# A change to a kernel

A Trainium2 kernel in Tile. Each change is traced through the code before it is run; then its result is given, and at the end why.

## The inputs

From the reference program:

~~~python
D_MODEL = 1024
BATCH = 1
SEQ = 256
DEPTH = 2
GRID_W = 64
CTX_LEN = 256
HEAD_DIM = 64
ROPE_THETA = 10000.0
A_HEADS = 8
A_KV_HEADS = 2
Q_BLOCK = 128
NA_HEADS = 8
NA_WIN_R = 8
NA_WIN_C = 16
ML_HEADS = 4
ML_HEAD_DIM = 128
ML_CHUNK = 64
N_BRANCH = 3
BRANCH_W = 512
N_GROUPS = 4
EXPERTS_PER_GROUP = 8
N_EXPERTS = N_GROUPS * EXPERTS_PER_GROUP
TOP_K = 2
D_EXPERT = 256
EPS = 1e-6
NEG_INF = -1e30
IN_SPLITS = (
    A_HEADS * HEAD_DIM, A_KV_HEADS * HEAD_DIM, A_KV_HEADS * HEAD_DIM,
    NA_HEADS * HEAD_DIM, NA_HEADS * HEAD_DIM, NA_HEADS * HEAD_DIM,
    ML_HEADS * ML_HEAD_DIM, ML_HEADS * ML_HEAD_DIM, ML_HEADS * ML_HEAD_DIM, ML_HEADS * ML_HEAD_DIM,
    2 * 2 * ML_HEADS,
    N_BRANCH * D_MODEL,
)
IN_WIDTH = sum(IN_SPLITS)
kernel_name = 'hybrid_gqa_natten_mlstm_hmoe_dit'
_drawn_inputs = setup_inputs
def setup_inputs(seed: int = 0) -> dict:
    key = jax.random.key(seed)
    ks = jax.random.split(key, 24)
    f32 = jnp.float32
    nrm = lambda k, shape, s: jax.random.normal(k, shape, f32) * s
    b_ml_i = nrm(ks[11], (DEPTH, 2, ML_HEADS), 0.1)
    b_ml_f = 3.0 + 3.0 * jax.random.uniform(ks[12], (DEPTH, 2, ML_HEADS), f32)
    return {
        'x': nrm(ks[0], (BATCH, SEQ, D_MODEL), 1.0),
        'c': nrm(ks[1], (BATCH, D_MODEL), 1.0),
        'ctx': nrm(ks[2], (BATCH, CTX_LEN, D_MODEL), 1.0),
        'c_ctx': nrm(ks[3], (D_MODEL,), 1.0),
        'w_mod': nrm(ks[4], (DEPTH, D_MODEL, 6 * D_MODEL), 0.5 * D_MODEL ** -0.5),
        'b_mod': nrm(ks[5], (DEPTH, 6 * D_MODEL), 0.02),
        'g_norm': 1.0 + nrm(ks[6], (DEPTH, 2, D_MODEL), 0.02),
        'w_in': nrm(ks[7], (DEPTH, D_MODEL, IN_WIDTH), D_MODEL ** -0.5),
        'b_merge': nrm(ks[8], (DEPTH, N_BRANCH, D_MODEL), 0.02),
        'g_qk': 1.0 + nrm(ks[9], (DEPTH, 4, HEAD_DIM), 0.02),
        'rpb': nrm(ks[10], (DEPTH, NA_HEADS, 2 * NA_WIN_R - 1, 2 * NA_WIN_C - 1), 0.1),
        'b_mlstm': jnp.stack([b_ml_i, b_ml_f], axis=2),
        'g_ml': 1.0 + nrm(ks[13], (DEPTH, ML_HEADS * ML_HEAD_DIM), 0.02),
        'w_branch': nrm(ks[14], (DEPTH, N_BRANCH, BRANCH_W, D_MODEL), BRANCH_W ** -0.5),
        'w_out': nrm(ks[15], (DEPTH, D_MODEL, D_MODEL), D_MODEL ** -0.5),
        'w_group': nrm(ks[16], (DEPTH, D_MODEL, N_GROUPS), D_MODEL ** -0.5),
        'b_group': nrm(ks[17], (DEPTH, N_GROUPS), 0.01),
        'w_router': nrm(ks[18], (DEPTH, D_MODEL, N_EXPERTS), D_MODEL ** -0.5),
        'b_router': nrm(ks[19], (DEPTH, N_EXPERTS), 0.01),
        'w_gate_up': nrm(ks[20], (DEPTH, N_EXPERTS, D_MODEL, 2 * D_EXPERT), D_MODEL ** -0.5),
        'w_down': nrm(ks[21], (DEPTH, N_EXPERTS, D_EXPERT, D_MODEL), D_EXPERT ** -0.5),
    }
def setup_inputs(seed=0):
    import zlib
    import numpy as np
    out = dict(_drawn_inputs(seed))
    spreads = {}
    factors = {'g_norm': 3.071,
     'b_merge': 8.0,
     'g_qk': 8.0,
     'rpb': 8.0,
     'g_ml': 8.0,
     'b_group': 8.0,
     'b_router': 7.69}
    for name, (base, spread) in spreads.items():
        noise = np.random.default_rng([zlib.crc32(name.encode()), seed]).standard_normal(out[name].shape)
        drawn = base * np.exp(spread * noise) if base else spread * noise
        out[name] = jnp.asarray(drawn.astype(out[name].dtype))
    for name, factor in factors.items():
        out[name] = (out[name] * factor).astype(out[name].dtype)
    return out
~~~

## The kernel

This version passes the check below. Parts that the changes do not touch are left out, as marked.

~~~python
from contextlib import ExitStack
import numpy as np
import concourse.bass as bass
import concourse.tile as tile
from concourse import mybir
from concourse._compat import with_exitstack
from concourse.masks import make_identity
F32 = mybir.dt.float32
F32R = mybir.dt.float32r
BF16 = mybir.dt.bfloat16
I32 = mybir.dt.int32
AF = mybir.ActivationFunctionType
ALU = mybir.AluOpType
AX = mybir.AxisListType
PSUM = bass.MemoryType.PSUM
DEPTH = 2
D = 1024
LAT = 256
CTX = 256
N = LAT + CTX
KT = D // 128
EPS = 1e-6
# ... lines 23 to 29 stand in the diff
    def __init__(self, tiles, per):
        self.tiles, self.per = tiles, per
    def __getitem__(self, k):
        return self.tiles[k // self.per][:, k % self.per]
@with_exitstack
def tile_backbone(ctx: ExitStack, tc: tile.TileContext, T, out):
    nc = tc.nc
    const = ctx.enter_context(tc.tile_pool(name="const", bufs=1))
    slab = ctx.enter_context(tc.tile_pool(name="slab", bufs=1))
    wp = ctx.enter_context(tc.tile_pool(name="wp", bufs=1))
    tp = ctx.enter_context(tc.tile_pool(name="tp", bufs=1))
    ps = ctx.enter_context(tc.tile_pool(name="ps", bufs=1, space=PSUM))
    cnt = [0]
# ... lines 43 to 49 stand in the diff
        t = slab.tile([128, 2048], dtype, tag=tag, name=nm(tag), bufs=SB[tag])
        v = t[:, :n]
        if len(shape) == 2:
            v = v.rearrange("p (a b) -> p a b", b=shape[1])
        elif len(shape) == 3:
            v = v.rearrange("p (a b c) -> p a b c", b=shape[1], c=shape[2])
        return v
    def t2(shape, dtype=F32, tag="t2", bufs=4):
        return tp.tile([128] + list(shape), dtype, tag=tag, name=nm(tag), bufs=bufs)
    def bank(tag, bufs):
        return ps.tile([128, 512], F32, tag=tag, name=nm(tag), bufs=bufs)
    def pmm():
        return bank("mm", 4)
    def pat():
        return bank("at", 2)
    def ptr():
        return bank("tr", 1)
    def transposed(dst, src, use=None):
        dst, src = (x if isinstance(x, list) else [x] for x in (dst, src))
        q, c = ptr(), 0
        n = dst[0].shape[1]
        for x in src:
# ... lines 72 to 78 left out
    def pao():
        return bank("ao", 1)
    def a2(shape, dtype=F32):
        return t2(shape, dtype, tag="a2", bufs=4)
    stream = ["p"]
    def small(shape, dtype=F32, tag=None, bufs=1):
        n = int(np.prod(shape))
        w = max(n, 8)
        if tag is None:
            if n <= 8:
                tag, bufs, w = "s1" + stream[0], (12 if stream[0] == "p" else 2), 8
            else:
                tag, bufs, w = "sm" + stream[0], (7 if stream[0] == "p" else 4), 32
        t = tp.tile([128, w], dtype, tag=tag, name=nm(tag), bufs=bufs)
        v = t[:, :n]
        if len(shape) == 2:
            v = v.rearrange("p (a b) -> p a b", b=shape[1])
        elif len(shape) == 3:
            v = v.rearrange("p (a b c) -> p a b c", b=shape[1], c=shape[2])
        return v
    ctile = {}
    def cst(name, shape, dtype=F32):
# ... lines 101 to 103 left out
    ident = cst("ident", [128])
# ... lines 105 to 107 left out
    def load(name, shape, src, eng=None):
        t = cst(name, shape)
        (eng or nc.gpsimd).dma_start(t, src)
        return t
    cT = load("cT", [KT, 2], T["cT"], nc.sync)
    bmod = load("bmod", [DEPTH, 48], T["bmod"], nc.sync)
    gnorm = load("gnorm", [DEPTH, 2, KT], T["gnorm"], nc.sync)
    X = [None]
    def load_x(src, tag, nt, eng=nc.scalar):
        X[0] = slabs(tag, nt)
        n = X[0].per
        for i, t in enumerate(X[0].tiles):
            eng.dma_start(t, src[:, n * i:n * i + n, :nt])
    bmerge = load("bmerge", [DEPTH, 3, KT], T["bmerge"])
    gml = load("gml", [DEPTH, 4], T["gml"])
    gqkT = load("gqkT", [DEPTH, 4], T["gqkT"])
    bml = load("bml", [DEPTH, 16], T["bml"].partition_broadcast(128))
    cmask = load("cmask", [64], T["cmask"])
    mmask = cst("mmask", [2, 2, 256], BF16)
    nc.gpsimd.dma_start(mmask, T["mmask"])
    tri = t2([4, 128], tag="t2")
# ... lines 129 to 135 stand in the diff
        out=before, in0=iota8.unsqueeze(1).to_broadcast([128, 8, 8]), in1=iota8.unsqueeze(2).to_broadcast([128, 8, 8]),
        op=ALU.is_lt)
    iota32 = load("iota32", [32], T["iota32"])
    iotap = load("iotap", [1], T["iotap"])
    id32 = cst("id32", [32], F32R)
    nc.vector.tensor_copy(id32, tri[:, 2, 0:32])
    tribs = cst("tribs", [128], BF16)
    nc.vector.tensor_copy(tribs, tri[:, 3])
    onesb = cst("onesb", [128], BF16)
    nc.vector.memset(onesb, 1.0)
    powm = cst("powm", [8])
    nc.vector.memset(powm, -0.5)
    hbm = cst("hbm", [DEPTH, 3, KT])
    nc.vector.tensor_scalar(hbm, bmerge, 0.5, None, op0=ALU.mult)
    hgml = cst("hgml", [DEPTH, 4])
# ... lines 151 to 153 left out
    th = small([KT, 2])
    nc.scalar.activation(th, cT, AF.Tanh, bias=0.0, scale=0.5)
    c2 = small([KT, 2])
    nc.vector.scalar_tensor_tensor(c2, th, 1.0, cT, op0=ALU.add, op1=ALU.mult)
    nc.vector.tensor_scalar(cpad[:, 0:16].rearrange("p (k v) -> p k v", v=2), c2, 0.5, None, op0=ALU.mult)
    WB = 3
    def wraw(src, shape):
        t = wp.tile([128, 2048], F32, tag="wraw", name=nm("wraw"), bufs=WB)
        v = t[:, :shape[0] * shape[1]].rearrange("p (a b) -> p a b", b=shape[1])
        nc.sync.dma_start(v, src)
        return v
# ... lines 165 to 171 left out
        for src in pieces:
            hi = wp.tile([128, 1024], F32R, tag="whi", name=nm("whi"), bufs=3)
            lo = wp.tile([128, 1024], F32R, tag="wlo", name=nm("wlo"), bufs=3)
# ... lines 175 to 182 left out
    modT = [cst(f"modT{l}", [48, 2]) for l in range(DEPTH)]
    def mod_chunk(l, m, acc=pmm, w=None):
        if w is None:
            w = wraw(T["wmod"][l, m], [KT, 256])
        p = acc()
        for kk in range(2):
            for j in range(4):
                k = 2 * j + kk
                nc.tensor.matmul(
                    p[32 * j:32 * j + 32, :256], lhsT=cpad[:, 2 * k:2 * k + 32], rhs=w[:, k], start=(kk == 0), stop=(kk == 1))
        sb = t2([512])[:, :256]
        nc.scalar.copy(sb, p[:, :256])
        for i in range(2):
            nc.tensor.transpose(p[:, 256 + 128 * i:384 + 128 * i], sb[:, 128 * i:128 * i + 128], ident)
        dst = modT[l][:, 2 * m:2 * m + 2]
        view = p[:, 256:512].rearrange("p (t j v) -> p t v j", t=2, j=4)[:, :, 0:2]
        nc.vector.tensor_reduce(dst, view, axis=AX.X, op=ALU.add)
        nc.vector.tensor_tensor(
            out=dst, in0=dst, in1=bmod[:, l, 2 * m:2 * m + 2].unsqueeze(2).to_broadcast([128, 2, 2]), op=ALU.add)
    first = (0, 4, 1, 5, 2, 6, 3, 7)
    mods = [(0, m) for m in range(8, 24)] + [(1, m) for m in first] + [(1, m) for m in range(8, 24)]
    def mod_fill(n, acc=pmm, stop=0):
        for _ in range(n):
            if len(mods) > stop:
                mod_chunk(*mods.pop(0), acc)
    class Stats:
        def __init__(self, nt, split=True):
# ... lines 210 to 224 left out
        def cols(self, p):
# ... lines 226 to 247 left out
    def norm_scale(l, which, ks):
        part = 0 if which == 0 else 3
# ... lines 250 to 256 left out
    def modulate(l, which, k, A, dst, xk, r, nt):
        part = 0 if which == 0 else 3
        xn = a2([512])
        (nc.gpsimd if k % 2 else nc.vector).tensor_tensor(out=xn[:, :nt], in0=xk[:, :nt], in1=r[:, :nt], op=ALU.mult)
        for v_ in range(nt // 256):
# ... lines 262 to 276 left out
    def slabs(tag, nq, dtype=F32):
        per = 2048 // nq
        return Slabs([s8(tag, [per, nq], dtype) for _ in range(KT // per)], per)
    def split_psum(hi, lo, p):
        nc.scalar.copy(hi, p)
        nc.vector.tensor_sub(lo, p, hi.bitcast(F32))
    def prep(src):
        return wsplit(wraw(src, [KT, 256]), [KT, 256])
    def mixers(l, need_ctx, xsrc, stats):
# ... lines 286 to 288 left out
        def scaled(ks, A=None):
# ... lines 290 to 296 left out
        def shifted(ks, A=None):
# ... lines 298 to 328 left out
        if l == 0:
# ... lines 330 to 342 left out
                nc.sync.dma_start(x.tiles[i // 2][:, 2 * (i % 2):2 * (i % 2) + 2], T["xT"][:, 2 * i:2 * i + 2])
            wm = {4: mod_w(4, "h")}
            w0 = wraw(win[12], [KT, 256])
# ... lines 346 to 399 left out
        def proj_t(src, ntt, wid=256):
# ... lines 401 to 417 left out
        def proj_f(src, nt, use, hh=hh, hl=hl):
# ... lines 419 to 461 left out
        def to_T(parts, H, dst, gain, lat_gain):
            for p in range(H // 2):
                q = pmm()
                for t in range(2 * len(parts)):
                    src = parts[t // 2][:, t % 2, 2 * p:2 * p + 2, :].rearrange("p h d -> p (h d)")
# ... lines 467 to 487 left out
        def attention(qT, kTv, vof, bias, yh, yl):
            def part(p, o, lat):
                k0, nkt = (0, 4) if lat else (2, 2)
                q0, nk = 128 * k0, 128 * nkt
                for qt in range(2):
                    PT = tp.tile([128, 2, 4, 128], F32, tag="PT", name=nm("PT"), bufs=PTB)
                    q = slice(q0 + 128 * qt, q0 + 128 * qt + 128)
                    S = [pat()[:, :nk] for _ in range(2)]
# ... lines 496 to 505 left out
                    if lat:
                        P = [a2([512]) for _ in range(2)]
                    else:
                        P = a2([512])
                        P = [P[:, 0:256], P[:, 256:512]]
# ... lines 511 to 542 left out
        def merge(br, yh, yl, G=None):
            for c in range(4):
                wb = wsplit(wraw(T["wbr"][l, br, c], [4, 256]), [4, 256])
                def branch(i, g):
                    f = 2 * c + i
                    bp = pmm()
                    cc = slice(128 * i, 128 * i + 128)
# ... lines 550 to 607 left out
        nc.scalar.activation(ab, ab, AF.Exp, bias=0.0, scale=-1.0)
        nc.scalar.activation(ab, ab, AF.Ln, bias=1.0, scale=1.0)
# ... lines 610 to 642 left out
        def gate_rows(h):
            nG[h] = tp.tile([128, 2, 512], F32, tag="PT", name=nm("nG"), bufs=PTB)
            for d in range(2):
                gp = pao()
# ... lines 647 to 655 left out
        def scan_tiles(h, lat):
# ... lines 657 to 659 left out
            W = s8(("y", "y", "mg")[unit[0] % 3], [2, 2, 512])
# ... lines 661 to 678 left out
            for j in range(2):
                t = tb + j
                S = pat() if lat else Sb[:, 256 * j:256 * j + 256]
# ... lines 682 to 694 left out
            for j in range(2):
                P = W[:, j, 0, :nk]
# ... lines 697 to 780 left out
        def bias(p, qt):
# ... lines 782 to 792 left out
        w0 = []
# ... lines 794 to 799 left out
        xT = X[0]
        mh = slabs("h", nq, F32R)
        ml = slabs("h", nq, F32R)
        for k in range(KT):
            nc.scalar.activation(mh[k][:, :nq], merged[0][k][:, :nq], AF.Copy, scale=0.5)
# ... lines 805 to 808 left out
        for c in range(4):
            wh, wl = wsplit(w0[c], [KT, 256]) if c < len(w0) else prep(T["wout"][l, c])
            for i in range(2):
                f = 2 * c + i
                p = pmm()
                cc = slice(128 * i, 128 * i + 128)
                for k in range(KT):
                    mm3(p[:, :nq], wh[k][:, cc], wl[k][:, cc], mh[k][:, :nq], ml[k][:, :nq], k == 0, k == KT - 1)
                for v_ in range(nq // 256):
                    s = slice(256 * v_, 256 * v_ + 256)
                    nc.vector.scalar_tensor_tensor(
                        xT[f][:, s], p[:, s], modT[l][:, 16 + f, v_:v_ + 1], xT[f][:, s], op0=ALU.mult, op1=ALU.add)
                st.step(xT[f])
                rt.step(xT[f], f)
# ... lines 823 to 867 stand in the diff
            mt = tp.tile([128, 4, 256], F32, tag="PT", name=nm("mt"), bufs=PTB).rearrange("p a b -> p (a b)")
            w = mt[:, 0:288].rearrange("p (k e) -> p k e", e=36)
            nc.gpsimd.dma_start(w, T["wr"][l])
            br = mt[:, 936:972]
            nc.gpsimd.dma_start(br, T["br"][l].partition_broadcast(128))
            self.lg = mt[:, 0:144].rearrange("p (t e) -> p t e", e=36)
            self.A = norm_scale(l, 1, slice(0, KT))
            self.c = mt[:, 864:936].rearrange("p (v e) -> p v e", e=36)
            self.wA = []
            cp = pat()
            for v_ in range(nt // 256):
                wa = mt[:, 288 * (v_ + 1):288 * (v_ + 2)].rearrange("p (k e) -> p k e", e=36)
                nc.vector.tensor_tensor(
                    out=wa, in0=w, in1=self.A[:, :, v_:v_ + 1].to_broadcast([128, KT, 36]), op=ALU.mult)
                self.wA.append(wa)
                for k in range(KT):
                    nc.tensor.matmul(
                        cp[:, 36 * v_:36 * v_ + 36], lhsT=modT[l][:, 24 + k, v_:v_ + 1].to_broadcast([128, 128]),
                        rhs=w[:, k], start=(k == 0), stop=(k == KT - 1))
                nc.vector.tensor_tensor(out=self.c[:, v_], in0=cp[:, 36 * v_:36 * v_ + 36], in1=br, op=ALU.add)
# ... lines 888 to 893 left out
        def finish(self, st):
            ntt = self.nt // 128
            r = self.r = st.cols(self.ps[:, 256:256 + 2 * ntt])
            lg = self.lg[:, :ntt]
            nc.vector.tensor_tensor(
                out=lg, in0=self.ps[:, :36 * ntt].rearrange("p (t e) -> p t e", e=36),
                in1=r.unsqueeze(2).to_broadcast([128, ntt, 36]), op=ALU.mult)
            for v_ in range(self.nt // 256):
                c = slice(2 * v_, 2 * v_ + 2)
                nc.vector.tensor_tensor(
                    out=lg[:, c], in0=lg[:, c], in1=self.c[:, v_:v_ + 1].to_broadcast([128, 2, 36]), op=ALU.add)
            return self.lg
    def first_max(src, shape, iota_b, red_shape):
        mx = small(red_shape)
        nc.vector.tensor_reduce(mx, src, axis=AX.X, op=ALU.max)
        full = [128] + list(shape)
        eq = small(shape)
        nc.vector.tensor_tensor(out=eq, in0=src, in1=mx.unsqueeze(2).to_broadcast(full), op=ALU.is_equal)
        nc.vector.scalar_tensor_tensor(eq, eq, -64.0, iota_b, op0=ALU.mult, op1=ALU.add)
        ix = small(red_shape)
        nc.vector.tensor_reduce(ix, eq, axis=AX.X, op=ALU.min)
        nc.vector.tensor_tensor(out=eq, in0=eq, in1=ix.unsqueeze(2).to_broadcast(full), op=ALU.is_equal)
        return mx, eq
# ... lines 917 to 928 stand in the diff
        gmx, goh = first_max(lgg, [ntt, 4], iota4, [ntt])
        le = t2([512])[:, :ntt * 32].rearrange("p (t g e) -> p t g e", t=ntt, g=4)
        nc.vector.tensor_tensor(
            out=le, in0=lg[:, :ntt, 4:36].rearrange("p t (g e) -> p t g e", g=4),
            in1=goh.unsqueeze(3).to_broadcast([128, ntt, 4, 8]), op=ALU.mult)
        les = small([ntt, 8])
        nc.vector.tensor_reduce(les, le.rearrange("p t g e -> p t e g"), axis=AX.X, op=ALU.add)
        big = [128, ntt, 8, 8]
        lj, li = les.unsqueeze(2).to_broadcast(big), les.unsqueeze(3).to_broadcast(big)
        ge, gt = (t2([512])[:, :ntt * 64].rearrange("p (t i j) -> p t i j", t=ntt, i=8) for _ in range(2))
        nc.vector.tensor_tensor(out=ge, in0=lj, in1=li, op=ALU.is_ge)
        nc.vector.tensor_tensor(out=gt, in0=lj, in1=li, op=ALU.is_gt)
        nc.vector.tensor_tensor(
            out=ge, in0=ge, in1=before.unsqueeze(1).to_broadcast(big), op=ALU.mult)
        nc.vector.tensor_tensor(out=ge, in0=ge, in1=gt, op=ALU.max)
        place = small([ntt, 8])
        nc.vector.tensor_reduce(place, ge, axis=AX.X, op=ALU.add)
        oh = small([ntt, 8])
        nc.vector.tensor_scalar(oh, place, 2.0, None, op0=ALU.is_lt)
        sel = tp.tile([128, 4, 32], BF16, tag="sel", name=nm("sel"), bufs=1)
        gb = goh.unsqueeze(3).to_broadcast([128, ntt, 4, 8])
        nc.vector.tensor_tensor(
            out=sel[:, :ntt].rearrange("p t (g e) -> p t g e", g=4), in0=gb,
            in1=oh.unsqueeze(2).to_broadcast([128, ntt, 4, 8]), op=ALU.mult)
# ... lines 953 to 961 stand in the diff
        key = rw[:, :ntt, 64:96]
        nc.vector.scalar_tensor_tensor(key, sel[:, :ntt], 1024.0, rkv, op0=ALU.mult, op1=ALU.add)
        ge = small([ntt, 4])
        nc.vector.tensor_tensor(out=ge, in0=lgg, in1=gmx.unsqueeze(2).to_broadcast([128, ntt, 4]), op=ALU.subtract)
        nc.scalar.activation(ge, ge, AF.Exp)
        pg = small([ntt])
        nc.vector.tensor_reduce(pg, ge, axis=AX.X, op=ALU.add)
        m1 = small([ntt])
        nc.vector.tensor_reduce(m1, les, axis=AX.X, op=ALU.max)
        pe = small([ntt, 8])
        nc.vector.tensor_tensor(out=pe, in0=les, in1=m1.unsqueeze(2).to_broadcast([128, ntt, 8]), op=ALU.subtract)
# ... lines 973 to 975 left out
        nc.vector.tensor_reduce(den, pe, axis=AX.X, op=ALU.add)
        nc.vector.tensor_mul(den, den, pg)
        nc.vector.reciprocal(den, den)
        nc.vector.tensor_tensor(out=pe, in0=pe, in1=den.unsqueeze(2).to_broadcast([128, ntt, 8]), op=ALU.mult)
        nc.vector.tensor_tensor(
            out=dw[:, :ntt].rearrange("p t (g e) -> p t g e", g=4), in0=gb,
            in1=pe.unsqueeze(2).to_broadcast([128, ntt, 4, 8]), op=ALU.mult)
# ... lines 983 to 990 left out
        rwT = tp.tile([128, 512], F32R, tag="ropet", name=nm("rwT"), bufs=1)
        nc.vector.tensor_copy(rwT[:96, :nt], tq[:96, :nt])
        mx = small([1])
        nc.vector.tensor_reduce(mx, key, axis=AX.XY, op=ALU.max)
        mp = ptr()
        nc.tensor.matmul(mp[0:1, 0:128], lhsT=mx, rhs=ident, start=True, stop=True)
        mi = tp.tile([1, 8], I32, tag="mi", name=nm("mi"), bufs=1)
        nc.vector.tensor_reduce(mi[:, 0:1], mp[0:1, 0:128], axis=AX.X, op=ALU.max)
        r = st.rows(rt.r)
        hth, htl = [], []
        for i in range(ntt // 2):
            hth.append(s8("h", [2, D], F32R))
            htl.append(s8("h", [2, D], F32R))
        for g in range(4):
            hk = []
            for k in (2 * g, 2 * g + 1):
                hk.append(t2([512]))
                modulate(l, 1, k, rt.A[:, k], hk[-1], xT[k], r, nt)
            for i in range(ntt // 2):
                q = pmm()
                for j in range(2):
                    for n_ in range(2):
                        o = 256 * j + 128 * n_
                        nc.tensor.transpose(
# ... lines 1015 to 1169 stand in the diff
            over = t2([512])[:, :ntt * 32].rearrange("p (t e) -> p t e", e=32)
            nc.vector.tensor_scalar(over, key, float(1024 + CAP), None, op0=ALU.is_ge)
            nc.vector.tensor_tensor(out=dw[:, :ntt], in0=dw[:, :ntt], in1=over, op=ALU.mult)
            ec = mt[:, 512:544]
            nc.vector.tensor_copy(ec, iota32)
            hT = Slabs([s8("mg", [4, N]) for _ in range(2)], 4)
            for t in range(ntt):
                for k in range(KT):
                    q = ptr()
                    c = slice(128 * k, 128 * k + 128)
# ... lines 1180 to 1224 stand in the diff
                    nxt[0].step(xT[f])
            else:
                for f in range(0, KT, 2):
                    emit(f)
        return nxt[0]
    st, rt = mixers(0, True, T["xT"], None)
    st = moe(0, N, st, rt)
    sp = ctx.enter_context(tc.tile_pool(name="spill", bufs=1, space=bass.MemoryType.DRAM))
    xs = sp.tile([128, KT, N], F32, name="xs")
    for i in range(2):
        nc.scalar.dma_start(xs[:, 4 * i:4 * i + 4], X[0].tiles[i])
    st, rt = mixers(1, False, xs, st)
    moe(1, LAT, st, rt)
def _pack(inputs):
    a = {k: np.asarray(v) for k, v in inputs.items()}
    P = 128
    def kmaj(w):
        return np.ascontiguousarray(w.reshape(w.shape[0] // P, P, w.shape[1]).transpose(1, 0, 2))
    T = {}
    tok = np.concatenate([a["x"][0], a["ctx"][0]], axis=0)
    T["xT"] = kmaj(tok.T)
# ... lines 1246 to 1256 left out
    rpb = np.stack([np.concatenate([rpb[:, :, :, 7 - r:11 - r] for r in (2 * qt, 2 * qt + 1)], axis=2)
                    for qt in range(2)], axis=2)
    T["rpb"] = np.ascontiguousarray(
        rpb.reshape(DEPTH, 4, 2, 2, P, 4, 64).transpose(0, 1, 3, 4, 2, 5, 6).reshape(DEPTH, 4, 2, P, 8, 64))
    T["wmod"] = np.ascontiguousarray(
        a["w_mod"].reshape(DEPTH, KT, P, 24, 256).transpose(0, 3, 2, 1, 4))
    w = a["w_in"]
    aq = np.concatenate([np.arange(64 * h, 64 * h + 64) for h in A_ORDER])
    cols = np.concatenate([
        np.arange(512, 768), aq, np.arange(1280, 2304), np.arange(768, 1280),
        np.arange(3328 + 256, 3840), np.arange(2304, 3328), np.arange(3840, 4352), np.arange(4368, 7440)])
    assert len(cols) == 28 * 256
    T["win"] = np.ascontiguousarray(
        w[:, :, cols].reshape(DEPTH, KT, P, 28, 256).transpose(0, 3, 2, 1, 4))
    pc = np.concatenate([np.arange(3328, 3328 + 256), np.arange(4352, 4368)])
    T["winp"] = np.ascontiguousarray(w[:, :, pc].reshape(DEPTH, KT, P, 272).transpose(0, 2, 1, 3))
    wb = a["w_branch"].copy()
    wb[:, 0] = a["w_branch"][:, 0][:, aq]
    T["wbr"] = np.ascontiguousarray(wb.reshape(DEPTH, 3, 4, P, 4, 256).transpose(0, 1, 4, 3, 2, 5))
    T["wout"] = np.ascontiguousarray(a["w_out"].reshape(DEPTH, KT, P, 4, 256).transpose(0, 3, 2, 1, 4))
    T["wr"] = np.ascontiguousarray(
# ... lines 1278 to 1286 stand in the diff
    C = {}
    t = np.arange(LAT)
    row, col = (t // 64).astype(np.float32), (t % 64).astype(np.float32)
    inv = np.float32(10000.0) ** (-np.arange(16, dtype=np.float32) / np.float32(16))
    ang = np.concatenate([row[:, None] * inv, col[:, None] * inv], axis=-1).astype(np.float32)
    cs = np.stack([np.cos(ang), np.sin(ang)], axis=1).astype(np.float32)
    C["rope"] = np.ascontiguousarray(cs.reshape(2, 128, 2, 32).transpose(1, 0, 2, 3))
    c = np.arange(64)
    st = np.clip(c - 8, 0, 48)
    ok = (c[None] >= st[:, None]) & (c[None] < st[:, None] + 16)
    cm = np.where(ok, 0.0, NEG).astype(np.float32)
    C["cmask"] = np.concatenate([cm, cm], axis=0)
    s = np.arange(256)
    mm = np.zeros((2, 2, 128, 256), np.float32)
    for qt in range(2):
        q = np.arange(128) + 128 * qt
        mm[qt, 0] = np.where(s[None] <= q[:, None], 0.0, -NEG)
        mm[qt, 1] = np.where(s[None] >= q[:, None], 0.0, -NEG)
    C["mmask"] = np.ascontiguousarray(mm.transpose(2, 0, 1, 3)).astype(mybir.dt.np(BF16))
    p = np.arange(128)
# ... lines 1307 to 1322 stand in the diff
    }
    out = nc.dram_tensor("out_x", (128, KT, LAT), F32, kind="ExternalOutput").ap()
    with tile.TileContext(nc, schedule_with_timeline_sim=True) as tc:
        tile_backbone(tc, T, out)
    r = run_bass_kernel_spmd(nc, [{"in_" + n: v for n, v in arrays.items()}], core_ids=[0])
    y = np.asarray(r.results[0]["out_x"])
    return np.ascontiguousarray(y.transpose(2, 1, 0).reshape(1, LAT, D))
~~~

## The check

Each version is built for the chip and then run in the instruction-level simulator with its race detector on. The run must end, and the outputs must be finite and agree with the reference within bounds. A version can fail by a data race, a semaphore race, a deadlock, NaN or inf, wrong values, a read of memory that it has not written, or a refusal by the build. The simulator fills memory that was never written with NaN and refuses most reads of bytes that still belong to an earlier tile. Tile gives a tile its slot at its first write; tiles of one tag take their slots in the order in which the code first writes them, while other ready work may be reordered; a deadlock over slots is found when the kernel is built.

## Change 1, to the kernel above

~~~diff
--- before.py
+++ after.py
@@ -23,7 +23,7 @@
 NEG = -1e30
 E_NUM = 32
 DE = 256
-CAP = 64
+CAP = 32
 PTB = 3
 A_ORDER = (0, 4, 1, 5, 2, 6, 3, 7)
 class Slabs:
@@ -43,7 +43,7 @@
     def nm(p):
         cnt[0] += 1
         return f"{p}_{cnt[0]}"
-    SB = {"h": 4, "mg": 2, "qkv": 6, "y": 2}
+    SB = {"h": 4, "mg": 2, "qkv": 6, "y": 3}
     def s8(tag, shape, dtype=F32):
         n = int(np.prod(shape))
         assert n <= 2048
@@ -129,7 +129,7 @@
     nc.gpsimd.dma_start(tri, T["tri"])
     trib = cst("trib", [2, 128], BF16)
     nc.vector.tensor_copy(trib, tri[:, 0:2])
-    iota64 = load("iota64", [64], T["iota64"])
+    iotas = load("iotas", [CAP], T["iotas"])
     iota8 = load("iota8", [8], T["iota8"])
     before = cst("before", [8, 8])
     nc.vector.tensor_tensor(
@@ -823,45 +823,36 @@
         start_fetch(l, nq)
         return st, rt
     fetched, slot_tags, lead = {}, [], []
-    last_pair = E_NUM // 2 - 1
+    NQ = E_NUM // 4
     def start_fetch(l, nt):
         if nt == N:
-            slot_tags[:] = ["qkv"] * 4 + ["mg"] * 2 + ["wraw"] * 3
+            slot_tags[:] = ["qkv"] * 4 + ["wraw"] * 3
+            fetch_up(l, 0, range(4))
         else:
             slot_tags[:] = ["qkv"] * 4 + ["mg", "y"] + ["qkv"] + ["h"] * 2 + ["wraw"] * 2 + ["mg", "wraw"] + ["whi", "wlo"] * 3
-        for hf in range(1 if nt == N else 2):
-            fetch_up(l, 0, (hf,))
-            fetch_up(l, 1, (hf,))
-        if nt != N:
+            fetch_up(l, 0)
+            fetch_up(l, 1)
             fetch_down(l, 0)
-    def fetch_slots(k, n):
+    def fetch_slot(src):
         def slot(k):
             tag = slot_tags.pop(0)
             if tag not in ("mg", "y"):
                 slot_tags.append(tag)
             if tag not in ("wraw", "whi", "wlo"):
-                return s8(tag, [k, n])
-            t = wp.tile([128, k * n], F32R if tag != "wraw" else F32, tag=tag, name=nm(tag), bufs=WB)
-            return (t.bitcast(F32) if tag != "wraw" else t).rearrange("p (a b) -> p a b", b=n)
+                return s8(tag, [k, 512])
+            t = wp.tile([128, k * 512], F32R if tag != "wraw" else F32, tag=tag, name=nm(tag), bufs=WB)
+            return (t.bitcast(F32) if tag != "wraw" else t).rearrange("p (a b) -> p a b", b=512)
         h = 2 if slot_tags[0] in ("whi", "wlo") else 1
-        return Slabs([slot(k // h) for _ in range(h)], k // h)
-    def fill(w, src, cols=slice(None)):
+        w = Slabs([slot(4 // h) for _ in range(h)], 4 // h)
         for i, t in enumerate(w.tiles):
-            nc.sync.dma_start(t[:, :, cols], src[:, w.per * i:w.per * i + w.per, cols])
-    def fetch_up(l, pr, hfs=(0, 1)):
-        if pr <= last_pair:
-            gu = fetched.setdefault(("up", pr), [[None, None], [None, None]])
-            for hf in hfs:
-                for e in range(2):
-                    gu[e][hf] = fetch_slots(4, 512)
-                    fill(gu[e][hf], T["wgu"][l, 2 * pr + e, :, 4 * hf:4 * hf + 4])
-    def fetch_down(l, pr):
-        if pr <= last_pair:
-            wd = fetched["down", pr] = [fetch_slots(2, D) for _ in range(2)]
-            halves = [slice(0, 512), slice(512, D)] if pr == last_pair else [slice(None)]
-            for cols in halves:
-                for e in range(2):
-                    fill(wd[e], T["wdn"][l, 2 * pr + e], cols)
+            nc.sync.dma_start(t, src[:, w.per * i:w.per * i + w.per])
+        return w
+    def fetch_up(l, q, ks=range(KT)):
+        if q < NQ:
+            fetched.setdefault(("up", q), []).extend(fetch_slot(T["wgu"][l, q, k]) for k in ks)
+    def fetch_down(l, q):
+        if q < NQ:
+            fetched["down", q] = [[fetch_slot(T["wdn"][l, q, cc, kk]) for kk in range(2)] for cc in range(2)]
     class Router:
         def __init__(self, l, nt):
             self.l, self.nt, self.ps = l, nt, pat()
@@ -917,12 +908,12 @@
     def moe(l, nt, st, rt):
         xT = X[0]
         ntt = nt // 128
-        npair = E_NUM // 2
+        ns = nt // 256
         lg = rt.finish(st)
         if l == 0:
             mod_fill(5)
-            fetch_up(l, 0, (1,))
-            fetch_up(l, 1, (1,))
+            fetch_up(l, 0, range(4, KT))
+            fetch_up(l, 1)
             fetch_down(l, 0)
         iota4 = iota8[:, 0:4].unsqueeze(1).to_broadcast([128, ntt, 4])
         lgg = lg[:, :ntt, 0:4]
@@ -953,9 +944,9 @@
         rk = pat()
         rkv = rk[:, :ntt * 32].rearrange("p (t e) -> p t e", e=32)
         for t in range(ntt):
-            for j in range(t + 1):
+            for j in range(2 * (t // 2), t + 1):
                 nc.tensor.matmul(
-                    rkv[:, t], lhsT=(tribs if j == t else onesb), rhs=sel[:, j], start=(j == 0), stop=(j == t))
+                    rkv[:, t], lhsT=(tribs if j == t else onesb), rhs=sel[:, j], start=(j % 2 == 0), stop=(j == t))
         mt = tp.tile([128, 4, 256], F32, tag="PT", name=nm("mt"), bufs=PTB).rearrange("p a b -> p (a b)")
         rw = mt[:, 0:384].rearrange("p (t e) -> p t e", e=96)
         dw = mt[:, 384:512].rearrange("p (t e) -> p t e", e=32)
@@ -1015,155 +1006,151 @@
                             q[:, o:o + 128], hk[n_][:, 256 * i + 128 * j:256 * i + 128 * j + 128], ident)
                 c = slice(256 * g, 256 * g + 256)
                 split_psum(hth[i][:, :, c], htl[i][:, :, c], q.rearrange("p (j c) -> p j c", j=2))
-        ys = {}
-        Cs = {}
+        ys, Cs, ths = {}, {}, {}
         nxt = [None]
-        def combine(pairs):
-            if l == 0 and pairs[-1] == npair - 1:
+        def combine(q):
+            if l == 0 and q == NQ - 1:
                 nxt[0] = Stats(nt, False)
             for f in range(KT):
                 p = pmm()
-                n_ = 0
-                for pr in pairs:
+                for v_ in range(ns):
+                    c = slice(256 * v_, 256 * v_ + 256)
                     for part in range(2):
                         nc.tensor.matmul(
-                            p[:, :nt], lhsT=ys[pr][:, part, 128 * f:128 * f + 128], rhs=Cs[pr][:, :nt],
-                            start=(n_ == 0), stop=(n_ == 2 * len(pairs) - 1))
-                        n_ += 1
-                for v_ in range(nt // 256):
+                            p[:, c], lhsT=ys[q, v_][:, part, 128 * f:128 * f + 128], rhs=Cs[q][:, c],
+                            start=(part == 0), stop=(part == 1))
+                for v_ in range(ns):
                     c = slice(256 * v_, 256 * v_ + 256)
                     nc.vector.scalar_tensor_tensor(
                         xT[f][:, c], p[:, c], modT[l][:, 40 + f, v_:v_ + 1], xT[f][:, c], op0=ALU.mult, op1=ALU.add)
                 if nxt[0] is not None:
                     nxt[0].step(xT[f])
-                if l == DEPTH - 1 and pairs[-1] == npair - 1 and f % 2 == 1:
+                if l == DEPTH - 1 and q == NQ - 1 and f % 2 == 1:
                     emit(f - 1)
         def emit(f):
             nc.sync.dma_start(out[:, f:f + 2], xT.tiles[0][:, f:f + 2])
-        def one_hots(q):
+        def one_hots(o):
             if nt == N:
                 t_ = wp.tile([128, 1024], F32R, tag="whi", name=nm("whi"), bufs=3)
             else:
                 t_ = tp.tile([128, 1024], F32R, tag="PT", name=nm("S"), bufs=PTB)
-            S = t_[:, :256 * ntt].rearrange("p (t e s) -> p t e s", t=ntt, e=4)
+            S = t_[:, :256 * ntt].rearrange("p (t e s) -> p t e s", t=ntt, e=8)
             for j in range(ntt):
                 nc.vector.tensor_tensor(
-                    out=S[:, j], in0=rw[:, j, 64 + 4 * q:68 + 4 * q].unsqueeze(2).to_broadcast([128, 4, 64]),
-                    in1=iota64.unsqueeze(1).to_broadcast([128, 4, 64]), op=ALU.is_equal)
-            return t_[:, :256 * ntt].rearrange("p (t n) -> p t n", t=ntt)
-        def gather(S, xe, k2):
+                    out=S[:, j], in0=rw[:, j, 64 + 8 * o:72 + 8 * o].unsqueeze(2).to_broadcast([128, 8, CAP]),
+                    in1=iotas.unsqueeze(1).to_broadcast([128, 8, CAP]), op=ALU.is_equal)
+            return t_[:, :256 * ntt].rearrange("p (v t n) -> p v t n", t=2, n=256)
+        def gather(S, v_, xe, k2):
             p = pmm()
             for k in (2 * k2, 2 * k2 + 1):
-                for t in range(ntt):
+                for t in range(2):
                     for part, ht in enumerate((hth, htl)):
                         nc.tensor.matmul(
                             p[:, 256 * (k % 2):256 * (k % 2) + 256],
-                            lhsT=ht[t // 2][:, t % 2, 128 * k:128 * k + 128], rhs=S[:, t],
-                            start=(t == 0 and part == 0), stop=(t == ntt - 1 and part == 1))
+                            lhsT=ht[v_][:, t, 128 * k:128 * k + 128], rhs=S[:, v_, t],
+                            start=(t == 0 and part == 0), stop=(t == 1 and part == 1))
             nc.scalar.copy(xe[:, 2 * k2:2 * k2 + 2], p.rearrange("p (k n) -> p k n", k=2))
         whs = tp.tile([128, 16], F32, tag="whs", name=nm("whs"), bufs=1)
         def scatter_mats(q):
-            sx = t2([4, 64], F32R)
-            nc.vector.tensor_copy(sx[:96], id32[:96, 4 * q:4 * q + 4].unsqueeze(2).to_broadcast([96, 4, 64]))
+            sx = t2([4, CAP], F32R)
+            nc.vector.tensor_copy(sx[:96], id32[:96, 4 * q:4 * q + 4].unsqueeze(2).to_broadcast([96, 4, CAP]))
             sx = sx.rearrange("p e s -> p (e s)")
             if nt == N:
-                ct = wp.tile([128, 1024], F32R, tag="wlo", name=nm("wlo"), bufs=3)
+                C = wp.tile([128, 1024], F32R, tag="wlo", name=nm("wlo"), bufs=3)
             else:
-                ct = t2([512], F32R)
-            for pi in range(2):
-                pr = 2 * q + pi
-                C = ct[:, nt * pi:nt * pi + nt]
-                Cs[pr] = C
-                kb = pao()
-                nc.tensor.matmul(
-                    kb[:, :nt], lhsT=sx[64:96, 128 * pi:128 * pi + 128], rhs=rwT[64:96, :nt], start=True, stop=True)
-                nc.vector.tensor_scalar(C[:, :nt], kb[:, :nt], iotap, None, op0=ALU.is_equal)
-                wbk = pao()
-                nc.tensor.matmul(
-                    wbk[:, :nt], lhsT=sx[0:64, 128 * pi:128 * pi + 128], rhs=rwT[0:64, :nt], start=True, stop=True)
-                junk = t2([512])
+                C = t2([512], F32R)
+            Cs[q] = C
+            kb = pao()
+            nc.tensor.matmul(kb[:, :nt], lhsT=sx[64:96], rhs=rwT[64:96, :nt], start=True, stop=True)
+            nc.vector.tensor_scalar(C[:, :nt], kb[:, :nt], iotap, None, op0=ALU.is_equal)
+            wbk = pao()
+            nc.tensor.matmul(wbk[:, :nt], lhsT=sx[0:64], rhs=rwT[0:64, :nt], start=True, stop=True)
+            junk = t2([512])
+            for v_ in range(ns):
+                c = slice(256 * v_, 256 * v_ + 256)
                 nc.vector.tensor_tensor_reduce(
-                    junk[:, :nt], wbk[:, :nt], C[:, :nt].bitcast(F32), 0.5, 0.0, ALU.mult, ALU.add, whs[:, pr:pr + 1])
-        def gate_up(pr, xe, gp, ks=range(KT)):
-            gu = fetched["up", pr]
+                    junk[:, c], wbk[:, c], C[:, c].bitcast(F32), 0.5, 0.0, ALU.mult, ALU.add,
+                    whs[:, 2 * q + v_:2 * q + v_ + 1])
+        def gate_up(q, xe, gps, ks=range(KT)):
             for k in ks:
-                for e in range(2):
-                    s0 = 128 * (pr % 2) + 64 * e
-                    nc.tensor.matmul(
-                        gp[64 * e:64 * e + 64], lhsT=xe[:, k, s0:s0 + 64], rhs=gu[e][k // 4][k % 4],
-                        start=(k == 0), stop=(k == KT - 1))
-        def swiglu(pr, gp):
+                w = fetched["up", q][k]
+                for v_ in range(ns):
+                    for e in range(4):
+                        s0 = 128 * (q % 2) + CAP * e
+                        nc.tensor.matmul(
+                            gps[v_][CAP * e:CAP * e + CAP], lhsT=xe[v_][:, k, s0:s0 + CAP], rhs=w[e],
+                            start=(k == 0), stop=(k == KT - 1))
+        def swiglu(q, v_, gp):
             th = a2([512])
             nc.scalar.activation(th[:, 0:256], gp[:, 0:256], AF.Tanh, bias=0.0, scale=0.5)
             nc.vector.scalar_tensor_tensor(
                 th[:, 0:256], th[:, 0:256], 1.0, gp[:, 0:256], op0=ALU.add, op1=ALU.mult)
             nc.vector.scalar_tensor_tensor(
-                th[:, 256:512], th[:, 0:256], whs[:, pr:pr + 1], gp[:, 256:512], op0=ALU.mult, op1=ALU.mult)
-            return th
-        def act_T(th):
-            q = ptr()
-            for i in range(2):
-                nc.tensor.transpose(q[:, 128 * i:128 * i + 128], th[:, 256 + 128 * i:384 + 128 * i], ident)
-            aT = t2([2, 256], tag="kva", bufs=2)[:, :, 0:128]
-            nc.scalar.copy(aT, q[:, 0:256].rearrange("p (a b) -> p a b", a=2))
+                th[:, 256:512], th[:, 0:256], whs[:, 2 * q + v_:2 * q + v_ + 1], gp[:, 256:512],
+                op0=ALU.mult, op1=ALU.mult)
+            ths[q, v_] = th
+        def act_T(q):
+            p = ptr()
+            for v_ in range(ns):
+                for i in range(2):
+                    c = 256 * v_ + 128 * i
+                    nc.tensor.transpose(p[:, c:c + 128], ths[q, v_][:, 256 + 128 * i:384 + 128 * i], ident)
+            aT = t2([ns, 2, 128], tag="kva", bufs=2)
+            nc.scalar.copy(aT, p[:, 0:nt].rearrange("p (v a b) -> p v a b", v=ns, a=2))
             return aT
-        def down(pr, aT):
-            wd = fetched.pop(("down", pr))
-            y = s8("mg", [2, D], F32R)
-            ys[pr] = y
+        def down(q, aT):
+            wd = fetched.pop(("down", q))
+            for v_ in range(ns):
+                ys[q, v_] = s8("mg", [2, D], F32R)
             for cc in range(2):
-                yp = pmm()
-                for kk in range(2):
-                    for e in range(2):
-                        nc.tensor.matmul(
-                            yp[64 * e:64 * e + 64], lhsT=aT[:, kk, 64 * e:64 * e + 64],
-                            rhs=wd[e][kk][:, 512 * cc:512 * cc + 512], start=(kk == 0), stop=(kk == 1))
                 c = slice(512 * cc, 512 * cc + 512)
-                split_psum(y[:, 0, c], y[:, 1, c], yp)
-            if pr % 2 == 1:
-                combine([pr - 1, pr])
-        def ahead(pr):
-            fetch_up(l, pr + 2)
-            fetch_down(l, pr + 1)
+                for v_ in range(ns):
+                    yp = pmm()
+                    for kk in range(2):
+                        for e in range(4):
+                            nc.tensor.matmul(
+                                yp[CAP * e:CAP * e + CAP], lhsT=aT[:, v_, kk, CAP * e:CAP * e + CAP],
+                                rhs=wd[cc][kk][e], start=(kk == 0), stop=(kk == 1))
+                    split_psum(ys[q, v_][:, 0, c], ys[q, v_][:, 1, c], yp)
         S = one_hots(0)
-        xe = s8("y", [KT, 256])
+        xe = [s8("y", [KT, 256]) for _ in range(ns)]
         scatter_mats(0)
-        gps = [pat(), pat()]
+        gps = [pat() for _ in range(ns)]
         for hf in range(2):
             for k2 in (2 * hf, 2 * hf + 1):
-                gather(S, xe, k2)
-            for pr in range(2):
-                gate_up(pr, xe, gps[pr], range(4 * hf, 4 * hf + 4))
-        pend = None
-        for q in range(8):
-            if q < 7:
-                S = one_hots(q + 1)
-                xe_next = s8("y", [KT, 256])
+                for v_ in range(ns):
+                    gather(S, v_, xe[v_], k2)
+            gate_up(0, xe, gps, range(4 * hf, 4 * hf + 4))
+        for q in range(NQ):
+            o = q // 2
+            if q % 2 == 0 and o < 3:
+                S = one_hots(o + 1)
+                xe_next = []
             if q > 0:
-                scatter_mats(q)
-            for pi in range(2):
-                pr = 2 * q + pi
-                if pend is not None:
-                    aT = act_T(pend[1])
-                ahead(pr)
-                gp = gps[pi] if q == 0 else pat()
-                if q > 0:
-                    gate_up(pr, xe, gp)
-                th = swiglu(pr, gp)
-                if pend is not None:
-                    down(pend[0], aT)
-                pend = pr, th
-                if q < 7:
-                    gather(S, xe_next, 2 * pi)
-                    gather(S, xe_next, 2 * pi + 1)
-            xe = xe_next
-        down(pend[0], act_T(pend[1]))
+                aT = act_T(q - 1)
+                gps = [pat() for _ in range(ns)]
+                gate_up(q, xe, gps)
+            for v_ in range(ns):
+                swiglu(q, v_, gps[v_])
+            fetch_up(l, q + 2)
+            fetch_down(l, q + 1)
+            if q > 0:
+                down(q - 1, aT)
+                combine(q - 1)
+            if q + 1 < NQ:
+                scatter_mats(q + 1)
+            if o < 3:
+                if ns == 2 or q % 2 == 0:
+                    xe_next.append(s8("y", [KT, 256]))
+                for k2 in range(4) if ns == 2 else (2 * (q % 2), 2 * (q % 2) + 1):
+                    gather(S, len(xe_next) - 1, xe_next[-1], k2)
+                if q % 2 == 1:
+                    xe = xe_next
+        down(NQ - 1, act_T(NQ - 1))
+        combine(NQ - 1)
         if l == 0:
             lead.append((prep(T["win"][1, 12]), norm_scale(1, 0, slice(0, KT))))
-            for _ in range(5):
-                w = s8("qkv", [KT, 256])
-                nc.sync.dma_start(w, T["wmod"][mods[0]])
-                mod_chunk(*mods.pop(0), pat, w)
+            mod_fill(5, pat)
         top = nc.values_load(mi[0:1, 0:1], min_val=0, max_val=2048,
                              skip_runtime_bounds_check_because="the key is 1024 + a rank below 512, or a rank")
         with tc.If(top >= 1024 + CAP):
@@ -1180,45 +1167,47 @@
                     nc.tensor.matmul(q[:, :128], lhsT=hth[t // 2][:, t % 2, c].bitcast(F32), rhs=ident, start=True, stop=False)
                     nc.tensor.matmul(q[:, :128], lhsT=htl[t // 2][:, t % 2, c].bitcast(F32), rhs=ident, start=False, stop=True)
                     nc.vector.tensor_copy(hT[k][:, 128 * t:128 * t + 128], q[:, :128])
-            with tc.For_i(0, E_NUM, 1) as e:
-                g0 = wraw(T["wgu"][l, bass.ds(e, 1), :, 0:4].rearrange("o p k n -> (o p) k n"), [4, 512])
-                g1 = wraw(T["wgu"][l, bass.ds(e, 1), :, 4:8].rearrange("o p k n -> (o p) k n"), [4, 512])
-                w0 = wraw(T["wdn"][l, bass.ds(e, 1)].rearrange("o p k n -> (o p) k n"), [2, 1024])
-                wq = small([32])
-                nc.vector.tensor_scalar(wq, ec, 0.0, 0.5, op0=ALU.is_equal, op1=ALU.mult)
-                nc.vector.tensor_scalar(ec, ec, -1.0, None, op0=ALU.add)
-                pickd = t2([512])[:, :ntt * 32].rearrange("p (t e) -> p t e", e=32)
-                nc.vector.tensor_tensor(
-                    out=pickd, in0=dw[:, :ntt], in1=wq.unsqueeze(1).to_broadcast([128, ntt, 32]), op=ALU.mult)
-                wt = small([ntt])
-                nc.vector.tensor_reduce(wt, pickd, axis=AX.X, op=ALU.add)
-                aT = s8("y", [2, 512])
-                for t in range(ntt):
-                    gp = pat()
-                    for k in range(KT):
-                        nc.tensor.matmul(
-                            gp, lhsT=hT[k][:, 128 * t:128 * t + 128], rhs=(g0, g1)[k // 4][:, k % 4],
-                            start=(k == 0), stop=(k == KT - 1))
-                    th = t2([512])
-                    nc.scalar.activation(th[:, 0:256], gp[:, 0:256], AF.Tanh, bias=0.0, scale=0.5)
-                    nc.vector.scalar_tensor_tensor(
-                        th[:, 0:256], th[:, 0:256], 1.0, gp[:, 0:256], op0=ALU.add, op1=ALU.mult)
-                    nc.vector.scalar_tensor_tensor(
-                        th[:, 256:512], th[:, 0:256], wt[:, t:t + 1], gp[:, 256:512], op0=ALU.mult, op1=ALU.mult)
-                    q = ptr()
-                    for i in range(2):
-                        nc.tensor.transpose(q[:, 128 * i:128 * i + 128], th[:, 256 + 128 * i:384 + 128 * i], ident)
-                    nc.scalar.copy(aT[:, :, 128 * t:128 * t + 128], q[:, 0:256].rearrange("p (a b) -> p a b", a=2))
-                for f in range(KT):
-                    p = pmm()
-                    for kk in range(2):
-                        nc.tensor.matmul(
-                            p[:, :nt], lhsT=w0[:, kk, 128 * f:128 * f + 128], rhs=aT[:, kk, :nt],
-                            start=(kk == 0), stop=(kk == 1))
-                    for v_ in range(nt // 256):
-                        c = slice(256 * v_, 256 * v_ + 256)
+            with tc.For_i(0, NQ, 1) as q4:
+                for e in range(4):
+                    g0, g1 = (wraw(
+                        T["wgu"][l, bass.ds(q4, 1), 4 * hf:4 * hf + 4, :, e].rearrange("o k p n -> p (o k) n"), [4, 512])
+                        for hf in range(2))
+                    w0 = wraw(T["wdn"][l, bass.ds(q4, 1), :, :, :, e].rearrange("o c k p n -> p (o c k) n"), [4, 512])
+                    wq = small([32])
+                    nc.vector.tensor_scalar(wq, ec, 0.0, 0.5, op0=ALU.is_equal, op1=ALU.mult)
+                    nc.vector.tensor_scalar(ec, ec, -1.0, None, op0=ALU.add)
+                    pickd = t2([512])[:, :ntt * 32].rearrange("p (t e) -> p t e", e=32)
+                    nc.vector.tensor_tensor(
+                        out=pickd, in0=dw[:, :ntt], in1=wq.unsqueeze(1).to_broadcast([128, ntt, 32]), op=ALU.mult)
+                    wt = small([ntt])
+                    nc.vector.tensor_reduce(wt, pickd, axis=AX.X, op=ALU.add)
+                    aT = s8("y", [2, 512])
+                    for t in range(ntt):
+                        gp = pat()
+                        for k in range(KT):
+                            nc.tensor.matmul(
+                                gp, lhsT=hT[k][:, 128 * t:128 * t + 128], rhs=(g0, g1)[k // 4][:, k % 4],
+                                start=(k == 0), stop=(k == KT - 1))
+                        th = t2([512])
+                        nc.scalar.activation(th[:, 0:256], gp[:, 0:256], AF.Tanh, bias=0.0, scale=0.5)
                         nc.vector.scalar_tensor_tensor(
-                            xT[f][:, c], p[:, c], modT[l][:, 40 + f, v_:v_ + 1], xT[f][:, c], op0=ALU.mult, op1=ALU.add)
+                            th[:, 0:256], th[:, 0:256], 1.0, gp[:, 0:256], op0=ALU.add, op1=ALU.mult)
+                        nc.vector.scalar_tensor_tensor(
+                            th[:, 256:512], th[:, 0:256], wt[:, t:t + 1], gp[:, 256:512], op0=ALU.mult, op1=ALU.mult)
+                        q = ptr()
+                        for i in range(2):
+                            nc.tensor.transpose(q[:, 128 * i:128 * i + 128], th[:, 256 + 128 * i:384 + 128 * i], ident)
+                        nc.scalar.copy(aT[:, :, 128 * t:128 * t + 128], q[:, 0:256].rearrange("p (a b) -> p a b", a=2))
+                    for f in range(KT):
+                        p = pmm()
+                        for kk in range(2):
+                            nc.tensor.matmul(
+                                p[:, :nt], lhsT=w0[:, 2 * (f // 4) + kk, 128 * (f % 4):128 * (f % 4) + 128], rhs=aT[:, kk, :nt],
+                                start=(kk == 0), stop=(kk == 1))
+                        for v_ in range(nt // 256):
+                            c = slice(256 * v_, 256 * v_ + 256)
+                            nc.vector.scalar_tensor_tensor(
+                                xT[f][:, c], p[:, c], modT[l][:, 40 + f, v_:v_ + 1], xT[f][:, c], op0=ALU.mult, op1=ALU.add)
             if nxt[0] is not None:
                 nxt[0].n = 0
                 for f in range(KT):
@@ -1278,9 +1267,9 @@
         np.concatenate([a["w_group"], a["w_router"]], axis=2).reshape(DEPTH, KT, P, 36).transpose(0, 2, 1, 3))
     T["br"] = np.ascontiguousarray(np.concatenate([a["b_group"], a["b_router"]], axis=1))
     T["wgu"] = np.ascontiguousarray(
-        a["w_gate_up"].reshape(DEPTH, E_NUM, KT, P, 512).transpose(0, 1, 3, 2, 4))
+        a["w_gate_up"].reshape(DEPTH, 8, 4, KT, P, 512).transpose(0, 1, 3, 4, 2, 5))
     T["wdn"] = np.ascontiguousarray(
-        a["w_down"].reshape(DEPTH, E_NUM, 2, P, D).transpose(0, 1, 3, 2, 4))
+        a["w_down"].reshape(DEPTH, 8, 4, 2, P, 2, 512).transpose(0, 1, 5, 3, 4, 2, 6))
     T.update(_constants())
     return T
 def _constants():
@@ -1307,16 +1296,16 @@
     C["tri"] = np.ascontiguousarray(np.stack(
         [(p[:, None] <= p[None]), (p[:, None] >= p[None]), (p[:, None] % 32 == p[None]), (p[:, None] < p[None])],
         axis=1).astype(np.float32))
-    C["iota64"] = np.tile(np.arange(64, dtype=np.float32) + 1024, (128, 1))
+    C["iotas"] = np.tile(np.arange(CAP, dtype=np.float32) + 1024, (128, 1))
     C["iota32"] = np.tile(np.arange(32, dtype=np.float32), (128, 1))
     C["iota8"] = np.tile(np.arange(8, dtype=np.float32), (128, 1))
-    C["iotap"] = (np.arange(128) % 64 + 1024).astype(np.float32).reshape(128, 1)
+    C["iotap"] = (np.arange(128) % CAP + 1024).astype(np.float32).reshape(128, 1)
     return C
 def kernel(**inputs):
     import concourse.bacc as bacc
     from concourse.bass_utils import run_bass_kernel_spmd
     arrays = _pack(inputs)
-    nc = bacc.Bacc("TRN2", target_bir_lowering=False, num_devices=1)
+    nc = bacc.Bacc("TRN2", target_bir_lowering=False, num_devices=1, dynamic_dma_scratch_size=4096)
     T = {
         n: nc.dram_tensor("in_" + n, v.shape, mybir.dt.from_np(v.dtype), kind="ExternalInput").ap()
         for n, v in arrays.items()
~~~

### Trace

1. The hunks, in order.
- `CAP` 64 to 32. `SB["y"]` 2 to 3, one more 8 KiB slab. `iotas` is [CAP].
- Fetches go per quad of experts: `fetch_up` takes 8 slots, `fetch_down` 4, each [4,512]. The layer 0 ring is qkv×4, wraw×3.
- `moe` head: layer 0 fetches up0 k4..7, up1, down0 after `mod_fill(5)`.
- Rank matmuls restart per 256-token stream in `rk` (tag "at").
- `combine`, `one_hots`, `gather`, `scatter_mats`, `gate_up`, `swiglu`, `act_T`, `down` and the main loop are rewritten. Tags, among others: mm, at, tr, ao, mg, y, whi, wlo, PT, t2, a2, kva.
- Tail: `mod_fill(5, pat)` now uses wraw.
- Overflow branch: `For_i` over 8 quads, 4 experts inside.
- Host layouts of wgu and wdn, `iotap % CAP`, and `dynamic_dma_scratch_size=4096`.

2. SBUF space. The y slab adds 8192 B and `iotas` drops 128 B. The scratch goes from 16 KiB (the Trainium skill, "SBUF — State Buffer", gives that carveout per partition) to 4096, which frees 12288 B if the unit is bytes per partition. `kva` at [2,2,128] is 2048 B, equal to the old [2,256]. The net is a gain of about 4 KiB. Whether a GpSimd DMA overflows the smaller ring: the printed ones are 128 rows with short runs, and the Trainium skill does not give a count per byte of scratch.

3. Layouts. wgu becomes [l,q,k,P,e,512], so `T["wgu"][l,q,k]` is [128,4,512] and `w[e]` is `tiles[e//per][:, e%per]`, expert 4q+e at k. wdn reshapes to (l,q,e,kk,P,cc,512), and transpose (0,1,5,3,4,2,6) gives (l,q,cc,kk,P,e,512). `wd[cc][kk][e]` agrees. In the branch, w0 index `2*(f//4)+kk` is (cc,kk) and columns `128*(f%4)` give f. `ec` falls once per expert, in order 4·q4+e. All indices match.

4. Ranks. For t=0..3, j runs (0), (0,1), (2), (2,3), with start at j=0 and 2. Each group closes before the next start in the bank, and a start clears bits and not data. Ranks count within a stream. Slot (v, e, s) with s<32 is matched by `iotas`, and ranks ≥32 go to the branch through `1024 + CAP`. C column block c belongs to stream v_, and `whs` index 2q+v_ is at most 15, inside 16.

5. Column tiles. `gps[v_][32e:32e+32]` writes quadrants 0..3, one group each. The Trainium skill, "PSUM — Partial Sum Buffer", says groups in different quadrants of one bank are independent. Partition 96 as an output start is among the tile positions 0/32/64/96. kb and wbk use K=32 at partition 64 and K=64 at 0, as separate `pao` tiles with one slot, each read before the next write. `act_T` copies `p[:, 0:nt]`: 512 or 256 columns, all written by the 2·ns transposes.

6. Layer 0 slot order. The ring has period 7, n mod 7 = 0..3 qkv and 4..6 wraw. The order is up0 (n0-7), up1 (8-15), down0 (16-19), up2 (20-27), down1 (28-31), up3 (32-39), down2 (40-43). qkv has 6 slots and wraw 3. All fetches sit on `nc.sync`. Is a tile waited on whose reader needs a later fetch?
- qkv sequence: 0,1,2,3,7,8,9,10,14,15,16,17,21,22,23,24,28,... Each waits for the tile six back: 9→0, 10→1, 14→2, 15→3, 16→7, 17→8, 21→9, 22→10, 23→14, 24→15, 28→16.
- wraw sequence: 4,5,6,11,12,13,18,19,20,25,26,27,32. Waits: 11→4, 18→11, 19→12, 20→13, 25→18, 26→19, 27→20, 32→25.
- PE order: gate_up(0), gate_up(1), down(0), gate_up(2), down(1), gate_up(3).
- up1 waits only on up0. down0 waits on up0 and up1. up2 waits on up1, on down0 (25→18, 26→19) and on its own k0 (27→20); gate_up runs k outermost over both streams, so k0 frees first.
- General case: the wait is at most 11 and at least 5 back. For down1 cc0 (28,29): 28→16, 29→17. For 30, 31: →21, 22, in gate_up(2). For up3: 32→25, 33→26, 34→27, 35→23, 36→24, 37→28, 38→29, 39→32. All readers precede gate_up(3) or are its earlier k.
- PE consumption order is up0, up1, down0, up2, down1, the same as fetch order, so a wait on an earlier fetch always points at an earlier reader. Within `down`, the distance of at least 5 exceeds its 4 tiles. In the first `gate_up(0)`, n4..7 wait on `mod_fill` tiles only, and no reader there needs up0.

7. mg and y in layer 0. `down` takes two mg tiles of two slots, read by `combine(q-1)` at once, so `down(q)` finds them freed. mg left the ring. y: xe holds 2. At q=0 the third is taken. At q=1 the fourth waits for `xe[0]`, last read by `gate_up(1)`, which is issued earlier in the same trip. At q=2 the fifth waits for the old `xe[1]`, already free. At q=6,7 nothing is added. `len(xe_next)-1` is 0 then 1, the stream index.

8. Layer 1 ring. One-shot mg, y, mg, then qkv×5, h×2, wraw×3, whi/wlo. n0-3 qkv, 4 mg, 5 y, 6 qkv, 7 h, 8 h, 9,10 wraw, 11 mg, 12 wraw, then 13,14,15 as whi+wlo halves [2,512]. down0 is qkv×4. h has 4 slots: n7, n8, hth, htl; later h fetches reuse n7, n8 after their gate_up. ys: n4 and n11 hold both mg slots until gate_up(0) and gate_up(1), which precede `down(0)`. y: n5, xe, xe_next make 3. The release of merged and earlier y tiles lies in lines left out. Consumption again follows fetch order. A whi/wlo fetch wait is 13 back and h about 13 back.

9. Other rotations. Layer 0: S on whi, at most two live of 3. C on wlo: C(q+1) is written after `combine(q-1)`, at most two live. a2 has 4 slots: th(q) pair is read by `act_T(q)` in trip q+1. Layer 1: C on t2 (4 slots). Per scatter the order is sx, C, junk. C(q) is allocation 3q+1; could 3q+5 = junk(q+1) be left waiting for its slot? Allocations: q: 3q,3q+1,3q+2; four later is 3q+5, junk(q+1). scatter_mats(q+1) is issued in trip q, while `combine(q)` reads C(q) in trip q+1. That read follows `swiglu(q+1)`, but does not depend on it: combine(q) needs ys(q), from act_T(q), th(q), whs(q), and wd(q).

10. Following step 9. If junk(q+1) had to wait for the release of C(q), that would need combine(q)'s matmuls. Those need `down(q)`, needing down-weights, fetched before up(q+2) and waiting on tiles read by gate_up(q+1) or earlier. gate_up(q+1) needs xe and a `pat` slot, none behind junk(q+1). Is there a slot edge back? `wbk` holds the single ao slot until junk(q+1) reads it; the next ao user is scatter(q+2), later still. No t2 tile is written between junk(q+1) and combine(q) in code order: trip q+1 takes other tags, tr, kva, at, a2, mg and mm among them. a2: `swiglu(q+1)` writes th by ACT, then its third op waits on whs(q+1). mm tiles in order: gathers of trip q, then yp, then combine's p; none depends on whs(q+1). With ready work free to be reordered, `act_T(q)`, `down(q)` and `combine(q)` can pass junk(q+1) on VectorE, release C(q), and the chain resumes. No cycle of slots or data exists. In the old code the order was sx, ct, junk, junk; the closure here rests on the missing edge, not on that.

11. Tail. `prep` and `mod_fill(5, pat)` use wraw after all fetches are consumed; at is free after swiglu(7). `emit` follows each odd `f` of the last combine.

12. Weighing. No certain fault was met. The riskiest access is the write of `junk` in layer 1, should it have to wait for the slot of `Cs[q]`; `combine` reads `ys` and `Cs[q]`, not `whs[q+1]`, so reordering would resolve it. A build deadlock there, or a refusal over the 4096 scratch, remain possible. The forecast is a pass.

Verdict before the run: it passes the check (chance of passing: 57 in 100).

### Result

The version deadlocked.

~~~text
DeadlockException: Deadlock detected!
Tile qkv_1072_6087 (needed by I-6088, InstDMACopy from kernel.py::848) is waiting for a slot of tag 'qkv' of pool 'slab' (bufs=6); all of that tag's slots are held by qkv_1002_5610, qkv_1003_5611, qkv_1048_5972, qkv_1049_5974, qkv_1050_5976, qkv_1051_5978.
Tile wraw_1076_6095 (needed by I-6096, InstDMACopy from kernel.py::848) is waiting for a slot of tag 'wraw' of pool 'wp' (bufs=3); all of that tag's slots are held by wraw_1069_6081, wraw_1070_6083, wraw_1071_6085.
Tile ao_1260_7018 (needed by I-7019, InstMatmult from kernel.py::1067) is waiting for a slot of tag 'ao' of pool 'ps' (bufs=1); all of that tag's slots are held by ao_1259_7015.
Tile wlo_1258_7014 (needed by I-7017, InstTensorScalarPtr from kernel.py::1065) is waiting for a slot of tag 'wlo' of pool 'wp' (bufs=3); all of that tag's slots are held by wlo_1143_6297, wlo_1173_6491, wlo_1215_6750.
If the tiles on a line above must be live at the same time, raise bufs= for their tag or give some of them another tag.
  line 1314, in kernel: with tile.TileContext(nc, schedule_with_timeline_sim=True) as tc:
~~~

## Trying a fix

The message says that qkv_1072, k=7 of layer 0's first up quad, waits while qkv_1048 to qkv_1051, its k=0..3, stay held; so do wraw_1069 to wraw_1071, k=4..6. `gate_up(0)` should release them. But `fetch_up` does `fetched.setdefault(("up", q), []).extend(...)`, and no line pops an "up" entry; only "down" is popped. Layer 1 appends its eight slots behind layer 0's, so `fetched["up", q][k]` with k below 8 names layer 0's tiles again. Their last reader then lies in layer 1, behind the waiting fetches. C(0) to C(2), wlo_1143, wlo_1173 and wlo_1215, stall with `combine(0)`, so C(3), wlo_1258, waits, and ao_1259 with it. A repair can empty the lists per layer; `start_fetch` runs once per layer before any fetch, while `fetch_up` builds quad 0 in two calls.

~~~diff
--- before.py
+++ after.py
@@ -826,4 +826,5 @@
     NQ = E_NUM // 4
     def start_fetch(l, nt):
+        fetched.clear()
         if nt == N:
             slot_tags[:] = ["qkv"] * 4 + ["wraw"] * 3
~~~

With the dictionary emptied, layer 1 reads its own weights and layer 0's up tiles end at their own `gate_up`. The two other held qkv tiles, likely the residual, leave four qkv and three wraw, and consumption follows fetch order seven slots back. No space is added. Left are faults the deadlock hid: the release of layer 1's slots in lines left out and the 4096 scratch. None shows in printed code, so a pass is more likely. Chance of passing: 76 in 100.

The patched version passed the check.

The run confirms the cause: with `fetched` emptied per layer, the deadlock is gone and the check passes in the simulator (the patched version was not run on a chip). It also shows that the faults the forecast left open, the slot releases in left-out lines and the 4096 scratch, do not fail the check. The patch cures the fault, adds no order and gives up no part of the change. One detail above is misread: ao_1259, the `kb` tile, holds the single ao slot because its reader writes the waiting C(3), and the tile that waits for that slot is ao_1260, the `wbk` tile.

## Why change 1 failed

A Tile slot is freed only after its tile's last traced access, and a handle left in a Python container can add a reader long after the intended ones. The kernel before the change also used `setdefault` and never popped "up", but `gu[e][hf] = fetch_slots(4, 512)` overwrote the stale entries in layer 1. Raising `bufs`, as the message suggests, would leave layer 1 on layer 0's weights (not run).

On a chip. The build stops while the instructions are being ordered, so no program exists and nothing reaches a chip.

The trace in hindsight. No step followed `fetched` across the two calls of `moe`. Step 8 says "Consumption again follows fetch order", assuming that `gate_up` in layer 1 reads layer 1's fetches. The printed `extend`, the `pop` for "down" alone and the index `[k]` show otherwise. Step 6's claim that "a wait on an earlier fetch always points at an earlier reader" counted only the layer 0 readers. Step 11's "after all fetches are consumed" is false for the same reason.

Step 6 also miscounts with "Each waits for the tile six back". The message shows two other tiles holding qkv slots, so the ring has four qkv and three wraw slots, as `slot_tags` lists them. Fetch n waits on n−7, not "at most 11 and at least 5 back". Fetch n7 waits on n0, so "n4..7 wait on `mod_fill` tiles only" is false, and n15 waits on n8, so "up1 waits only on up0" is too. Fetches n16 to n19 wait on n9 to n12, so "down0 waits on up0 and up1" should name up1 alone.

Step 9's "at most two live" for C on wlo holds in code order only. Nothing makes the write of C(q+1) wait for `combine(q-1)`, and the message shows C(0), C(1) and C(2) held together.

The write of `junk` and the 4096 scratch, named in step 12, stand unchanged in the patched version, which passed.

To carry over. When a change alters how tile handles are stored in a Python container shared by several calls (assignment turned into `extend`), list the container's contents at the second call and check which tile each index names. A stale handle that is read adds a late reader and holds that tile's slot until then.
